# A change to a kernel

A Trainium2 kernel in Tile for eight cores. Each change is traced through the code before it is run; then its result is given, and at the end why.

## The inputs

From the reference program:

~~~python
D_MODEL = 1024
BATCH = 1
SEQ = 512
DEPTH = 2
GROUP_WIDTH = D_MODEL // 4
N_GROUP_HEADS = 4
HEAD_DIM = GROUP_WIDTH // N_GROUP_HEADS
SC_KERNEL = 3
CF_KERNEL = 31
FFN_KERNEL = 3
MOBA_BLOCK = 256
MOBA_TOPK = 3
QUERY_BLOCK = 128
ROPE_THETA = 500000.0
ROPE_DIM = HEAD_DIM // 4
MLA_Q_RANK = 3 * GROUP_WIDTH // 2
MLA_KV_RANK = GROUP_WIDTH // 2
MLA_NOPE_DIM = HEAD_DIM
MLA_ROPE_DIM = HEAD_DIM // 2
MLA_V_DIM = HEAD_DIM
D_FF = ((8 * D_MODEL // 3 + 127) // 128) * 128
EPS = 1e-6
NEG = -1e30
SC_COLS = 3 * GROUP_WIDTH
CF_COLS = 2 * GROUP_WIDTH
MOBA_COLS = 3 * GROUP_WIDTH
MLA_COLS = MLA_Q_RANK + MLA_KV_RANK + MLA_ROPE_DIM
IN_COLS = SC_COLS + CF_COLS + MOBA_COLS + MLA_COLS
SPLITS = (SC_COLS, SC_COLS + CF_COLS, SC_COLS + CF_COLS + MOBA_COLS)
MIX_WIDTH = 4 * GROUP_WIDTH
kernel_name = "hybrid_parallel_conv_moba_mla_block"
_drawn_inputs = setup_float32
def setup_float32(seed: int = 0) -> dict:
    key = jax.random.key(0)
    ks = jax.random.split(key, 20)
    f32 = jnp.float32
    def nrm(k, shape, scale):
        return jax.random.normal(k, shape, f32) * scale
    def gain(k, shape):
        return 1.0 + 0.02 * jax.random.normal(k, shape, f32)
    L = DEPTH
    return {
        "x": jax.random.normal(ks[0], (BATCH, SEQ, D_MODEL), f32),
        "norm_mix_pre": gain(ks[1], (L, D_MODEL)),
        "norm_mix_post": gain(ks[2], (L, D_MODEL)),
        "norm_ffn_pre": gain(ks[3], (L, D_MODEL)),
        "norm_ffn_post": gain(ks[4], (L, D_MODEL)),
        "w_in": nrm(ks[5], (L, D_MODEL, IN_COLS), D_MODEL ** -0.5),
        "conv_a": nrm(ks[6], (L, SC_KERNEL, GROUP_WIDTH), SC_KERNEL ** -0.5),
        "conv_b": nrm(ks[7], (L, CF_KERNEL, GROUP_WIDTH), CF_KERNEL ** -0.5),
        "conv_b_bias": nrm(ks[8], (L, GROUP_WIDTH), 0.01),
        "ln_b_gain": gain(ks[9], (L, GROUP_WIDTH)),
        "ln_b_bias": nrm(ks[10], (L, GROUP_WIDTH), 0.01),
        "mla_q_norm": gain(ks[11], (L, MLA_Q_RANK)),
        "mla_kv_norm": gain(ks[12], (L, MLA_KV_RANK)),
        "w_uq": nrm(ks[13], (L, MLA_Q_RANK, N_GROUP_HEADS * (MLA_NOPE_DIM + MLA_ROPE_DIM)), MLA_Q_RANK ** -0.5),
        "w_ukv": nrm(ks[14], (L, MLA_KV_RANK, N_GROUP_HEADS * (MLA_NOPE_DIM + MLA_V_DIM)), MLA_KV_RANK ** -0.5),
        "w_out": nrm(ks[15], (L, MIX_WIDTH, D_MODEL), MIX_WIDTH ** -0.5),
        "w_ffn_up": nrm(ks[16], (L, D_MODEL, 2 * D_FF), D_MODEL ** -0.5),
        "conv_ffn": nrm(ks[17], (L, FFN_KERNEL, 2 * D_FF), FFN_KERNEL ** -0.5),
        "w_ffn_down": nrm(ks[18], (L, D_FF, D_MODEL), D_FF ** -0.5),
    }
def setup_float32(seed=0):
    import zlib
    import numpy as np
    out = dict(_drawn_inputs(seed))
    spreads = {}
    factors = {'norm_ffn_post': 3.274,
     'conv_b_bias': 4.33,
     'ln_b_gain': 10.462,
     'ln_b_bias': 35.045,
     'mla_q_norm': 8.0,
     'mla_kv_norm': 8.0}
    for name, (base, spread) in spreads.items():
        noise = np.random.default_rng([zlib.crc32(name.encode()), seed]).standard_normal(out[name].shape)
        drawn = base * np.exp(spread * noise) if base else spread * noise
        out[name] = __import__('jax').numpy.asarray(drawn.astype(out[name].dtype))
    for name, factor in factors.items():
        out[name] = (out[name] * factor).astype(out[name].dtype)
    return out
def setup_inputs():
    return {k: jnp.asarray(v).astype(jnp.bfloat16) for k, v in setup_float32(0).items()}
~~~

## The kernel

This version passes the check below. Parts that the changes do not touch are left out, as marked.

~~~python
import numpy as np
import ml_dtypes
from concourse import bass, mybir
BF = mybir.dt.bfloat16
F32 = mybir.dt.float32
F16 = mybir.dt.float16
ALU = mybir.AluOpType
ACT = mybir.ActivationFunctionType
AX = mybir.AxisListType
G8 = [list(range(8))]
ALLX = ("core_a", "core_b", "hbm")
HEADX = ("core_a", "core_b")
D = 1024
S = 512
# ... lines 15 to 28 left out
def _tables():
    def ropes(dim):
        inv = 1.0 / (THETA ** (np.arange(0, dim, 2, dtype=np.float32) / np.float32(dim)))
        ang = np.arange(S, dtype=np.float32)[:, None] * inv[None, :].astype(np.float32)
# ... lines 33 to 35 left out
    cosk = np.ones((64, S), np.float32)
    sink = np.zeros((64, S), np.float32)
# ... lines 38 to 44 left out
    rows = np.arange(S).reshape(8, 2, 32)
# ... lines 46 to 48 left out
    mr = np.stack([mla[:, 64 * c : 64 * c + 64] for c in range(8)])
# ... lines 50 to 58 left out
    kt = np.concatenate([cosk, sink, rot], axis=1)
    tf = np.concatenate([np.broadcast_to(kt[None], (8, 64, 1088)), cq, mq, mr], axis=2)
    tm = np.concatenate([np.stack(mt), np.stack(mq2)], axis=2)
    return dict(
        tf=np.ascontiguousarray(tf).astype(np.float16),
        tm=np.ascontiguousarray(tm).astype(ml_dtypes.bfloat16),
    )
def kernel(tc, ins, outs):
    nc = tc.nc
    V, A, P, T = nc.vector, nc.scalar, nc.gpsimd, nc.tensor
# ... lines 69 to 71 left out
    with es:
        es.enter_context(tc.manual_schedule())
        cst = es.enter_context(tc.sbuf_pool(name="cst", bufs=1))
        wk = es.enter_context(tc.sbuf_pool(name="wk", bufs=1))
        rot2 = es.enter_context(tc.sbuf_pool(name="rot2", bufs=2))
# ... lines 77 to 80 left out
        def mmt(shape=(128, 512), dt=F32, name="mm"):
            return pmm.tile(list(shape), dt, name=name, tag="mm")
# ... lines 83 to 89 left out
        pidS = nc.sync.partition_id()
# ... lines 91 to 95 left out
        dr = {k: nc.inline_tensor(v, name="tab_" + k) for k, v in tb.items()}
# ... lines 97 to 103 left out
        ident = cst.tile([128, 128], BF, name="ident")
        P.memset(ident[:], 0.0)
        P.affine_select(out=ident[:], in_=ident[:], compare_op=ALU.not_equal, fill=1.0, base=0,
# ... lines 107 to 110 left out
        cc0 = es0.enter_context(tc.collective(replica_groups=G8, shared_outs=[xg0[0][:], xg0[1][:], rg0[:]], sems=3))
# ... lines 112 to 119 left out
        A.preload_act_table_set("natural_log_exp_and_others")
# ... lines 121 to 125 left out
        V.tensor_tensor(out=cen[:], in0=ident[:], in1=nJ[:], op=ALU.add)
        nid = cst.tile([128, 128], BF, name="nid")
        V.tensor_scalar(nid[:], ident[:], -1.0, None, ALU.mult)
# ... lines 129 to 133 left out
        for l in range(L):
            w = {}
            w["T"] = cst.tile([128, 8, 3, 128], BF, name=f"wT{l}")
            w["M"] = cst.tile([128, 8, 576], BF, name=f"wM{l}")
            w["UQ"] = cst.tile([128, 3, 128], BF, name=f"wUQ{l}")
            w["UKV"] = cst.tile([128, 128], BF, name=f"wUKV{l}")
# ... lines 140 to 143 left out
        hS = pidS // 2
        def gate(dst, src):
            P.tensor_copy(dst, src)
# ... lines 147 to 150 left out
        def load_t(l, t):
# ... lines 152 to 157 left out
            for c0, n, off, st in sp[t]:
                nc.sync.dma_start(
                    out=W[l]["T"][:, :, t, c0 : c0 + n],
                    in_=wi[:, :, bass.ds((pidS if st == 32 else hS) * st + off, n)],
                )
        def load_u(l):
            w = W[l]
            nc.sync.dma_start(out=w["UQ"][:, :, 0:96], in_=ins["w_uq"][l, :, :].rearrange("(k p) n -> p k n", p=128))
            nc.sync.dma_start(out=w["UKV"][:], in_=ins["w_ukv"][l, :, :])
# ... lines 167 to 181 left out
            nc.sync.dma_start(out=w["O"][64:128, 4:8, :], in_=wo[768:1024, :].rearrange("(h p) n -> p h n", p=64))
        def load_up(l):
            w = W[l]
            wu = ins["w_ffn_up"][l, :, :].rearrange("(k p) n -> p k n", p=128)
            nc.sync.dma_start(out=w["U"][:, :, 0:352], in_=wu[:, :, bass.ds(pidS * 352, 352)])
            nc.sync.dma_start(out=w["U"][:, :, 352:704], in_=wu[:, :, bass.ds(pidS * 352 + 2816, 352)])
        def load_down(l):
            w = W[l]
            wd = ins["w_ffn_down"][l, :, :]
            nc.sync.dma_start(out=w["D"][:, 0:2, :], in_=wd[0:256, :].rearrange("(t p) n -> p t n", p=128))
            nc.sync.dma_start(out=w["D"][0:96, 2, :], in_=wd[256:352, :])
        tabf = cst.tile([128, 1920], F16, name="tabf")
        tabm = cst.tile([128, 320], BF, name="tabm")
        def load_tabf():
            nc.sync.dma_start(out=tabf[64:128, :], in_=dr["tf"][bass.ds(pidS, 1), :, :].rearrange("a p f -> (a p) f"))
# ... lines 197 to 206 stand in the diff
            T.transpose(out=xtp[:, k, :], in_=xin[:, 128 * k : 128 * k + 128], identity=ident[0:64, 0:64])
        colsN = cst.tile([128, 16], F32, name="colsN")
        tp = smt([128, 16], BF, name="tpn")
        T.transpose(out=tp[:], in_=stN[:], identity=ident[0:16, 0:16])
        V.tensor_copy(colsN[:], tp[:])
        colsQ = cst.tile([128, 8], F32, name="colsQ")
        identh = cst.tile([128, 128], F16, name="identh")
        colsB = cst.tile([128, 48], F32, name="colsB")
        def gcol(n, l):
            t, o = (colsN, 8 * l) if n == 0 else (colsB, 16 * (n - 1) + 8 * l)
            return t[:, o : o + 8].unsqueeze(2).to_broadcast([128, 8, 64])
        xs = rot2.tile([128, 8, 64], BF, name="xs", tag="xs")
        for h in range(2):
            hs = slice(4 * h, 4 * h + 4)
            V.tensor_tensor(out=xs[:, hs, :], in0=xtp[:, hs, :], in1=gcol(0, 0)[:, hs, :], op=ALU.mult)
            inc0 = cc0.remote_dma_broadcast_einops(
                xg0[h][:], xs[:, hs, :].rearrange("p k m -> p (k m)"), remote_sem=cc0.sems[h], repeat="R p f -> S p R f")
        gate(W[0]["T"][0:1, 0, 1, 0:1], xs[0:1, 0, 0:1])
        load_t(0, 1)
        load_t(0, 0)
        load_tabf()
        for n, nm in enumerate(["norm_mix_post", "norm_ffn_pre", "norm_ffn_post"]):
            nc.gpsimd.dma_start(out=stB[16 * n : 16 * n + 16, :],
                                in_=ins[nm][:, :].rearrange("l (k p) -> (l k) p", p=128))
# ... lines 231 to 236 stand in the diff
            tp = smt([128, 8], BF, name="tpq")
            T.transpose(out=tp[:], in_=stQ[:], identity=ident[0:8, 0:8])
            V.tensor_copy(colsQ[:], tp[:])
            tp = smt([64, 70], BF, name="tpa")
            T.transpose(out=tp[:], in_=stA[:], identity=ident[0:70, 0:70])
            V.tensor_copy(colsA[:], tp[:])
            V.memset(colsC[96:128, :, 7:8], 0.0)
            for j in range(4):
# ... lines 245 to 250 stand in the diff
            V.tensor_copy(stL2[:].rearrange("q b (r p) -> q b r p", r=8), stL[:].rearrange("q (r b p) -> q b r p", r=8, b=2))
            tp = smt([128, 2, 4], BF, name="tpl")
            for b in range(2):
                T.transpose(out=tp[:, b, :], in_=stL2[:, b, :], identity=ident[0:4, 0:4])
            V.tensor_copy(colsL[:], tp[:])
            tf = smt([128, 3, 12], BF, name="tpf")
            for t in range(3):
                kt_ = 128 if t < 2 else 96
                T.transpose(out=tf[0:kt_, t, :], in_=stF[:, 128 * t : 128 * t + kt_], identity=ident[0:12, 0:12])
            V.tensor_copy(colsF[:, 0:2, :], tf[:, 0:2, :])
            V.tensor_copy(colsF[0:96, 2, :], tf[0:96, 2, :])
            tp = smt([128, 48], BF, name="tpb")
            T.transpose(out=tp[:], in_=stB[:], identity=ident[0:48, 0:48])
            V.tensor_copy(colsB[:], tp[:])
        Dg = []
# ... lines 266 to 286 stand in the diff
        U = [cst.tile([128, 514], F16, name=f"U{i}") for i in range(6)]
        Vm = cst.tile([128, 4, 128], BF, name="Vm")
        VM = cst.tile([128, 4, 128], BF, name="VM")
        for j in range(4):
            V.tensor_copy(id4[32 * j : 32 * j + 32, :], ident[32 * j : 32 * j + 32, 32 * j : 32 * j + 32])
        def prep_pads():
            P.memset(Vm[:, :, 64:128], 1.0)
            P.memset(VM[:, :, 0:64], 1.0)
            P.memset(W[0]["T"][:, :, 2, 96:128], 0.0)
            P.memset(W[1]["T"][:, :, 2, 96:128], 0.0)
            for u in U:
                P.memset(u[:, 0:2], 0.0)
        wsc = pwm.tile([128, 512], F32, name="wsc")
        def warm(n, cols=128):
            for _ in range(n):
                T.matmul(out=wsc[:, 0:cols], lhsT=ident[:], rhs=ones[:, 0:cols], start=True, stop=True)
# ... lines 303 to 305 left out
        def rstd_of(dst, ps, n):
            ln = rot2.tile([128, 64], F32, name="ln", tag="ln")
            A.activation(out=ln[:], in_=ps, func=ACT.Ln, scale=1.0 / n, bias=epsc[:])
            A.activation(out=dst, in_=ln[:], func=ACT.Exp, scale=-0.5)
        def bc(r):
            return r.unsqueeze(1).to_broadcast([128, 8, 64])
        class RstdX:
            def __init__(s, x):
                s.x = x
                s.sq = rot2.tile([128, 8, 64], BF, name="sq", tag="sq")
            def square(s, h):
                hs = slice(4 * h, 4 * h + 4)
                A.activation(out=s.sq[:, hs, :], in_=s.x[:, hs, :], func=ACT.Square)
# ... lines 319 to 324 left out
            def rstd(s):
                r = rot2.tile([128, 64], F32, name="r", tag="r")
                rstd_of(r[:], s.ps[:], 1024)
                return r
        def post(x, yps, n, l, nxt, v):
            H = [slice(0, 4), slice(4, 8)]
            sq = rot2.tile([128, 8, 64], BF, name="sq", tag="sq")
            ps = smt([128, 3, 64])
            yg = wk.tile([128, 8, 64], F32, name="yg", tag="yg")
            xa = x
            if nxt is not None:
# ... lines 336 to 338 left out
                y2 = wk.tile([128, 8, 64], BF, name="y2", tag="E1")
            for h in range(2):
                A.activation(out=sq[:, H[h], :], in_=yps[h], func=ACT.Square)
                V.tensor_tensor(out=yg[:, H[h], :], in0=yps[h], in1=gcol(n, l)[:, H[h], :], op=ALU.mult)
                if nxt is not None:
                    P.tensor_tensor(out=xy[:, H[h], :], in0=x[:, H[h], :], in1=yg[:, H[h], :], op=ALU.mult)
            warm(5)
            colsum(sq, range(0, 4), ps[:, 0, :], 8)
            warm(3)
            colsum(sq, range(4, 8), ps[:, 0, :], 8)
            r = rot2.tile([128, 64], F32, name="r", tag="r")
            rstd_of(r[:], ps[:, 0, :], 1024)
            xs = rot2.tile([128, 8, 64], F16 if nxt == (0, 1) else BF, name="xs", tag="xs")
            if nxt is None:
                for h in range(2):
                    V.tensor_tensor(out=yg[:, H[h], :], in0=yg[:, H[h], :], in1=bc(r[:])[:, H[h], :], op=ALU.mult)
                    V.tensor_tensor(out=xs[:, H[h], :], in0=xa[:, H[h], :], in1=yg[:, H[h], :], op=ALU.add)
                return None, xs, None, None
            yn = wk.tile([128, 8, 64], F32, name="yn", tag="xgm1" if nxt[0] else "xgf1")
            for h in range(2):
                A.activation(out=y2[:, H[h], :], in_=yg[:, H[h], :], func=ACT.Square)
                V.tensor_tensor(out=yn[:, H[h], :], in0=yg[:, H[h], :], in1=gcol(*nxt)[:, H[h], :], op=ALU.mult)
            warm(4)
            colsum(xy, range(8), ps[:, 1, :], 8)
            colsum(y2, range(8), ps[:, 2, :], 8)
            for h in range(2):
                V.tensor_tensor(out=yn[:, H[h], :], in0=yn[:, H[h], :], in1=bc(r[:])[:, H[h], :], op=ALU.mult)
                V.tensor_tensor(out=xs[:, H[h], :], in0=xa[:, H[h], :], in1=yn[:, H[h], :], op=ALU.add)
            vn = rot2.tile([128, 64], F32, name="v", tag="v")
            V.tensor_tensor(out=vn[:], in0=ps[:, 2, :], in1=r[:], op=ALU.mult)
            V.scalar_tensor_tensor(out=vn[:], in0=ps[:, 1, :], scalar=2.0, in1=vn[:], op0=ALU.mult, op1=ALU.add)
            V.tensor_tensor(out=vn[:], in0=vn[:], in1=r[:], op=ALU.mult)
            V.scalar_tensor_tensor(out=vn[:], in0=vn[:], scalar=0.0, in1=v[:], op0=ALU.add, op1=ALU.add)
            rn = rot2.tile([128, 64], F32, name="rn", tag="rn")
            rstd_of(rn[:], vn[:], 1024)
            xn = rot2.tile([128, 8, 64], F32, name="x", tag="x")
            def update():
                V.tensor_tensor(out=yg[:], in0=yg[:], in1=bc(r[:]), op=ALU.mult)
                V.tensor_tensor(out=xn[:], in0=x[:], in1=yg[:], op=ALU.add)
            return (xn, update), xs, vn, rn
        def gather_x(xs, r, nm, dt=BF):
            xg = [wk.tile([128, 8, 256], dt, name=f"xg{nm}{h}", tag=f"xg{nm}{h}") for h in range(2)]
            rg = wk.tile([128, 8, 64], F32, name=f"rg{nm}", tag=f"rg{nm}")
            with tc.collective(replica_groups=G8, shared_outs=[xg[0][:], xg[1][:], rg[:]], sems=3) as cc:
                for h in range(2):
                    inc = cc.remote_dma_broadcast_einops(
                        xg[h][:], xs[:, 4 * h : 4 * h + 4, :].rearrange("p k m -> p (k m)"),
                        remote_sem=cc.sems[h], repeat="R p f -> S p R f")
                inc2 = cc.remote_dma_broadcast_einops(rg[:], r[:], remote_sem=cc.sems[2], repeat="R p f -> S p R f")
                for h in range(2):
                    cc.wait_inc(cc.sems[h], inc, acquire=[xg[h][:]])
                cc.wait_inc(cc.sems[2], inc2, acquire=[rg[:]])
# ... lines 391 to 394 left out
        class Attn:
            def __init__(s, qT, kT, Vt, scale, Y2, ob, rc):
                s.qT, s.kT, s.Vt, s.scale, s.Y2, s.ob = qT, kT, Vt, scale, Y2, ob
# ... lines 398 to 400 left out
            def smax(s, t):
                N = 256 * (t + 1)
                sp = mmt(name="sp")
                T.matmul(out=sp[:, 0:N], lhsT=s.qT[:, 128 * t : 128 * t + 128], rhs=s.kT[:, 0:N], start=True, stop=False)
                T.matmul(out=sp[:, N - 256 : N], lhsT=ident[:], rhs=mskS, start=False, stop=True)
                m = rot2.tile([128, 1], F32, name="mx", tag="mx")
                V.reduce_max(out=m[:], in_=sp[:, 0:N], axis=AX.X)
                A.activation(out=s.diag[:, t, :], in_=nid[:], func=ACT.Copy, scale=m[:])
            def probs(s, gi):
                g = ((0, 1), (2, 3))[gi]
                st = mmt(name="st")
                g0 = offs[g[0]]
                for kb in g:
                    q0 = 64 * kb
                    o0 = offs[kb] - g0
                    n = 256 - q0
                    T.matmul(out=st[:, o0 : o0 + n], lhsT=s.kT[:, 128 * kb : 128 * kb + 128], rhs=s.qT[:, q0:256], start=(kb == g[0]), stop=False, skip_group_check=True)
                    T.matmul(out=st[:, o0 : o0 + 64], lhsT=ident[:], rhs=mskT, start=False, stop=False, skip_group_check=True)
                dd = s.diag[:].rearrange("p a b -> p (a b)")
                for kb in g:
                    q0 = 64 * kb
                    o0 = offs[kb] - g0
                    n = 256 - q0
                    T.matmul(out=st[:, o0 : o0 + n], lhsT=ones[:], rhs=dd[:, q0:256], start=False, stop=True, skip_group_check=True)
                n = sum(256 - 64 * kb for kb in g)
                A.activation(out=s.pT[:, g0 : g0 + n], in_=st[:, 0:n], func=ACT.Exp, scale=float(s.scale))
            def pv(s):
                s.ov = mmt((128, 256), name="ov")
                for kb in range(4):
                    q0 = 64 * kb
                    T.matmul(out=s.ov[:, q0:256], lhsT=s.Vt[:, kb, :], rhs=s.pT[:, offs[kb] : offs[kb] + 256 - q0],
                             start=(kb == 0), stop=(kb == 3))
            def norm(s):
                ob, db = s.ob, 64 - s.ob
                rc = s.rc[ob : ob + 64, :]
                A.activation(out=rc, in_=s.ov[db : db + 64, :], func=ACT.Ln)
                A.activation(out=rc, in_=rc, func=ACT.Exp, scale=-1.0)
                V.tensor_tensor(out=s.Y2[ob : ob + 64, :], in0=s.ov[ob : ob + 64, :], in1=rc, op=ALU.mult)
        def own(ap):
            return ap.rearrange("p (s h i) -> p s h i", s=8, h=2)[:, :, bass.ds(parV, 1), :]
        def ownA(ap):
            return ap.rearrange("p (s h i) -> p s h i", s=8, h=2)[:, :, bass.ds(parA, 1), :]
        def own256(ap):
            return ap.rearrange("p (s o i) -> p s o i", s=8, o=1)
        def mixer(x, xs, v, r, l):
            w = W[l]
            if l:
                x, update = x
            zm = pac.tile([128, 512], F32, name="zm", tag="ac0")[:, 0:320].rearrange("p (j m) -> p j m", j=5)
            csq = wk.tile([128, 4, 64], BF, name="csq")
            zps = mmt((128, 2, 64), name="zps")
            Ep = {}
            def proj(t, ks):
                if t not in Ep:
                    Ep[t] = mmt()
                for k in ks:
                    T.matmul(out=Ep[t][:].rearrange("p (r m) -> p r m", r=8), lhsT=w["T"][:, k, t, :], rhs=xk(xg, k), start=(k == 0), stop=(k == 7))
            def evict(t):
                e = wk.tile([128, 512], F16, name=f"E{t}", tag=f"E{t}")
                V.tensor_tensor(out=e[:], in0=Ep[t][:], in1=rgf, op=ALU.mult)
                return e
            def own_down(hx):
                for j in (4, 0, 1, 2, 3):
                    for k in range(8):
                        if j < 4:
                            T.matmul(out=zm[:, j, :], lhsT=w["M"][:, k, 128 * j : 128 * j + 128], rhs=hx[:, k, :], start=(k == 0), stop=(k == 7))
                        else:
                            T.matmul(out=zm[64:128, 4, :], lhsT=w["M"][:, k, 512:576], rhs=hx[:, k, :], start=(k == 0), stop=(k == 7))
            def zsum():
                for k in range(3):
                    T.matmul(out=zps[:, 0, :], lhsT=ones[:], rhs=csq[:, k, :], start=(k == 0), stop=(k == 2))
                T.matmul(out=zps[:, 1, :], lhsT=ones[:], rhs=csq[:, 3, :], start=True, stop=True)
            zg = wk.tile([128, 4, 64], F32, name="zg")
            k1 = wk.tile([128, 64], F32, name="k1")
# ... lines 475 to 484 stand in the diff
                xgf = wk.tile([128, 8, 64], F32, name="xgf", tag="yg")
                V.tensor_tensor(out=xgf[:], in0=x[:], in1=gcol(0, l), op=ALU.mult)
                xg, rg = xg0, rg0
                rgf = rg[:].rearrange("p r m -> p (r m)")
                h16 = wk.tile([128, 8, 64], F16, name="h16")
                for h in range(2):
                    hs = slice(4 * h, 4 * h + 4)
                    V.tensor_tensor(out=h16[:, hs, :], in0=xgf[:, hs, :], in1=bc(r[:])[:, hs, :], op=ALU.mult)
# ... lines 493 to 502 stand in the diff
                A.activation(out=lnq[:, 0, :], in_=zps[:, 0, :], func=ACT.Ln, scale=1.0 / 384, bias=epsc[:])
                A.activation(out=lnq[:, 1, :], in_=zps[:, 1, :], func=ACT.Ln, scale=1.0 / 128, bias=epsc[:])
            else:
                xg, rg = gather_x(xs, r, "m", F16)
                rgf = rg[:].rearrange("p r m -> p (r m)")
                own_down(xs)
                A.activation(out=csq[:], in_=zm[:, 0:4, :], func=ACT.Square)
                proj(1, range(0, 4))
                zsum()
                proj(1, range(4, 8))
                zgain()
                ms = wk.tile([128, 2, 64], F32, name="ms")
                for i, n in enumerate((384, 128)):
                    V.scalar_tensor_tensor(out=ms[:, i, :], in0=v[:], scalar=n * EPS / 1024, in1=zps[:, i, :], op0=ALU.mult, op1=ALU.add)
                    A.activation(out=lnq[:, i, :], in_=ms[:, i, :], func=ACT.Ln, scale=1.0 / n, bias=eps2[:])
                V.tensor_tensor(out=k1[64:96, :], in0=k1[64:96, :], in1=k2[64:96, :], op=ALU.add)
                V.tensor_tensor(out=kr[64:96, :], in0=k1[64:96, :], in1=r[64:96, :], op=ALU.mult)
            A.activation(out=rq[:], in_=lnq[:], func=ACT.Exp, scale=-0.5)
            m1 = wk.tile([128, 4, 64], F16, name="m1")
# ... lines 522 to 580 stand in the diff
            A.copy(out=own256(QM[0:64, :]), in_=ownA(qp[0:64, :]))
# ... lines 582 to 601 stand in the diff
            Y1b = wk.tile([64, 512], F16, name="Y1b")
            A.activation(out=Y1b[32:64, :], in_=cp2[32:64, :], func=ACT.Identity, bias=colsA[32:64, 68 + l : 69 + l])
            y1b = wk.tile([128, 2, 64], F16, name="y1b")
            with tc.collective(replica_groups=G8, shared_outs=[y1b[:]], sems=1) as cc:
                i1 = cc.remote_dma_broadcast_einops(y1b[:], Y1b[32:64, :], remote_sem=cc.sems[0], rearrange="R (a p) (S m) -> S (R p) a m", sizes=dict(a=2))
# ... lines 607 to 645 stand in the diff
                V.scalar_tensor_tensor(out=xz[:, a, :], in0=xc[:, a, :], scalar=colsL[:, a, l : l + 1], in1=rl[:], op0=ALU.mult, op1=ALU.mult)
# ... lines 647 to 655 stand in the diff
                cc.wait_inc(cc.sems[0], i1, acquire=[y2g[:]])
            A.activation(out=tl[:], in_=tl[:], func=ACT.Ln, bias=1.0)
            A.activation(out=tl[:], in_=tl[:], func=ACT.Exp, scale=-1.0)
            yb = wk.tile([128, 2, 64], F16, name="yb")
            V.tensor_tensor(out=yb[:], in0=xz[:], in1=tl[:], op=ALU.mult)
            yps = acc2("yps")
            def wo(kk, j, rhs):
                T.matmul(out=yps[j // 4][:, j % 4, :], lhsT=w["O"][:, kk, 128 * j : 128 * j + 128], rhs=rhs,
                         start=(kk == 0 and j % 4 == 0), stop=(kk == 7), skip_group_check=True)
            for kk in range(2):
                for j in range(8):
                    wo(kk, j, y1g[:, kk, :])
            warm(16)
            for kk in (2, 3):
                for j in range(8):
# ... lines 671 to 675 left out
        def ffn(x, xs, v, r, l):
            w = W[l]
            x, update = x
            order = [3, 0, 4, 1, 5, 2]
            ups = {}
            def up_mm(i, ks):
                half, t = divmod(i, 3)
                kt_ = 128 if t < 2 else 96
                if i not in ups:
                    ups[i] = mmt()
                c0 = 352 * half + 128 * t
                for k in ks:
                    T.matmul(out=ups[i][0:kt_, :].rearrange("p (r m) -> p r m", r=8), lhsT=w["U"][:, k, c0 : c0 + kt_], rhs=xk(xg, k), start=(k == 0), stop=(k == 7))
            xg, rg = gather_x(xs, r, "f")
            A.preload_act_table_set("silu_and_others")
            warm(30)
            rgf = rg[:].rearrange("p r m -> p (r m)")
            gate(w["D"][0:1, 0, 0:1], xg[0][0:1, 0, 0:1])
            load_down(l)
            if l == 0:
                load_m(1)
                for t in (1, 0, 2):
                    load_t(1, t)
# ... lines 699 to 705 stand in the diff
            cvs = {}
            def up(i):
                kt_ = 128 if i % 3 < 2 else 96
                up_mm(i, range(8))
                V.tensor_tensor(out=U[i][0:kt_, 2:514], in0=ups[i][0:kt_, :], in1=rgf[0:kt_, :], op=ALU.mult)
# ... lines 711 to 722 stand in the diff
                        V.scalar_tensor_tensor(out=cp[0:kt_, :], in0=U[i][0:kt_, tap : tap + 512], scalar=col(tap), in1=cp[0:kt_, :], op0=ALU.mult, op1=ALU.add)
                    cvs[i] = cp
                if half == 0:
                    tgs[t] = rot2.tile([128, 512], F16, name="tg", tag="tg")
                    A.activation(out=tgs[t][0:kt_, :], in_=cp[0:kt_, :], func=ACT.Silu)
            def glu(t):
                kt_ = 128 if t < 2 else 96
# ... lines 730 to 742 stand in the diff
            fps = acc2("fps")
            dps = {}
            def down(j, ts):
                if j not in dps:
                    dps[j] = mmt(name="dp")
                for t in ts:
# ... lines 749 to 755 stand in the diff
            down(2, (0, 1))
            down(3, (0, 1))
            if l == 0:
                rot_in(1)
                rot_uq(1)
            incs = []
            with tc.collective(replica_groups=G8, shared_outs=[p[:] for p in pg], sems=len(PJ)) as cc:
                for i, p in enumerate(PJ):
                    for jj, j in enumerate(p):
                        down(j, (2,) if j < 4 else (0, 1, 2))
                        if j % 2:
                            V.tensor_copy(PT[i][:, jj, :], dps[j][:])
                        else:
                            A.copy(out=PT[i][:, jj, :], in_=dps[j][:])
                    incs.append(cc.remote_dma_broadcast_einops(pg[i][:], PT[i][:], remote_sem=cc.sems[i], rearrange="R p j (S m) -> S p R j m"))
                for i in range(len(PJ)):
                    cc.wait_inc(cc.sems[i], incs[i], acquire=[pg[i][:]])
            for i, p in enumerate(PJ):
                h, o = divmod(p[0], 4)
                if i in (2, 3):
                    warm(5)
                for R in range(8):
                    T.matmul(out=fps[h][:, o : o + len(p), :], lhsT=ident[:], rhs=pg[i][:, R, :, :],
                             start=(o == 0 and R == 0), stop=(R == 7), skip_group_check=True)
# ... lines 780 to 783 left out
        warm(34)
# ... lines 785 to 787 left out
        inc1 = cc0.remote_dma_broadcast_einops(rg0[:], r0[:], remote_sem=cc0.sems[2], repeat="R p f -> S p R f")
# ... lines 789 to 791 left out
        nc.sync.dma_start(out=tabm[:], in_=dr["tm"][bass.ds(pidS, 1), :, :].rearrange("a p f -> (a p) f"))
        cf = ins["conv_ffn"][:, :, :].rearrange("l t n -> (l t) n")
        for half in range(2):
            nc.sync.dma_start(out=stF[6 * half : 6 * half + 6, :], in_=cf[:, bass.ds(pidS * 352 + 2816 * half, 352)])
        nc.sync.dma_start(out=stL[0:2, :], in_=ins["ln_b_gain"][:, :])
        nc.sync.dma_start(out=stL[2:4, :], in_=ins["ln_b_bias"][:, :])
        for h in range(2):
            cc0.wait_inc(cc0.sems[h], inc0, acquire=[xg0[h][:]])
        cc0.wait_inc(cc0.sems[2], inc1, acquire=[rg0[:]])
# ... lines 801 to 807 left out
        for k in range(8):
            T.transpose(out=ops[k // 4][:, 128 * (k % 4) : 128 * (k % 4) + 128], in_=xs[:, k, :], identity=ident[:])
        V.tensor_copy(orow[:, 0:512], ops[0][:])
        A.copy(out=orow[:, 512:1024], in_=ops[1][:])
        ogs = [wk.tile([64, 8, 256], BF, name=f"og{i}", tag=f"xg{'mf'[i // 2]}{i % 2}") for i in range(4)]
        with tc.collective(replica_groups=G8, shared_outs=[o[:] for o in ogs], sems=4) as cc:
            for i in range(4):
                i1 = cc.remote_dma_broadcast_einops(ogs[i][:], orow[:, 256 * i : 256 * i + 256], remote_sem=cc.sems[i], repeat="R p f -> S p R f")
            for i in range(4):
                cc.wait_inc(cc.sems[i], i1, acquire=[ogs[i][:]])
        for i in range(4):
            nc.sync.dma_start(out=out[0, :, 256 * i : 256 * i + 256].rearrange("(r p) c -> p r c", p=64), in_=ogs[i][:])
~~~

## The check

Each version is built for the chip and then run in the instruction-level simulator with its race detector on. The run must end, and the outputs must be finite and agree with the reference within bounds. A version can fail by a data race, a semaphore race, a deadlock, NaN or inf, wrong values, a read of memory that it has not written, or a refusal by the build. The simulator fills memory that was never written with NaN and refuses most reads of bytes that still belong to an earlier tile. Tile gives a tile its slot at its first write; tiles of one tag take their slots in the order in which the code first writes them, while other ready work may be reordered; a deadlock over slots is found when the kernel is built. The race detector takes semaphore waits and drains, with what follows from them, as order. Queue order serves between TensorE's matmuls and transposes, except in the row-tile case below; on another engine it does not order a compute instruction's write after an earlier compute instruction's read, whatever the distance. It also counts as data races, when nothing orders them, two engines on one PSUM bank and 32-partition quadrant, reads included; two matmuls from different row tiles of one tiling mode into one bank and quadrant; and two Pool instructions in which different Q7 cores both read or both write the same 16 partitions, the cores being counted from each operand's start partition. A wait on an engine's compute instruction covers its earlier compute instructions. Most reads of SBUF or PSUM bytes last written under another tensor's name are refused, padding included.

## Change 1, to the kernel above

~~~diff
--- before.py
+++ after.py
@@ -197,10 +197,12 @@
         kt = tabf[:, 0:1088]
         cq = tabf[:, 1088:1600]
         mq = tabf[:, 1600:1856]
-        mr = tabf[:, 1856:1920]
         mskT = tabm[:, 0:64]
         mskS = tabm[:, 64:320]
         load_m(0)
+        mrt = cst.tile([128, 64], F16, name="mrt")
+        mr = mrt
+        nc.sync.dma_start(out=mrt[64:128, :], in_=dr["tf"][bass.ds(pidS, 1), :, 1856:1920].rearrange("a p f -> (a p) f"))
         x = rot2.tile([128, 8, 64], F32, name="x", tag="x")
         xtp = pac.tile([128, 8, 64], BF, name="xtp", tag="ac0")
         for k in range(8):
@@ -231,6 +233,7 @@
         V.tensor_copy(x[:], xtp[:])
         colsA = cst.tile([64, 70], F32, name="colsA")
         colsC = cst.tile([128, 2, 8], F32, name="colsC")
+        colsD = cst.tile([128, 6], F32, name="colsD")
         colsF = cst.tile([128, 3, 12], F32, name="colsF")
         colsL = cst.tile([128, 2, 4], F32, name="colsL")
         def prep_colsA():
@@ -245,6 +248,7 @@
                 n = 8 if j < 3 else 7
                 V.tensor_copy(colsC[32 * j : 32 * j + 32, :, 0:n],
                               colsA[0:32, 6:68].rearrange("p (l t) -> p l t", l=2)[:, :, j : j + 4 * (n - 1) + 1 : 4])
+            V.tensor_copy(colsD[64:96, :], colsA[0:32, 0:6])
             V.tensor_copy(identh[:], ident[:])
         def prep_late():
             stL2 = cst.tile([4, 2, 128], BF, name="stL2")
@@ -266,21 +270,18 @@
         for l in range(L):
             Dg.append(dict(
                 ff=cst.tile([128, 9, 128], BF, name=f"dff{l}"),
-                ca=cst.tile([32, 3, 32], BF, name=f"dca{l}"),
-                cb=cst.tile([128, 8, 32], BF, name=f"dcb{l}"),
+                                cb=cst.tile([128, 8, 32], BF, name=f"dcb{l}"),
             ))
         id4 = cst.tile([128, 32], BF, name="id4")
         def prep_conv(l, E):
-            for tap in range(3):
-                E.tensor_scalar(Dg[l]["ca"][:, tap, :], ident[0:32, 0:32], colsA[0:32, 3 * l + tap : 1 + 3 * l + tap], None, ALU.mult)
             for m in range(8):
                 E.tensor_scalar(Dg[l]["cb"][:, m, :], id4[:], colsC[:, l, m : m + 1], None, ALU.mult)
         def prep_ff(l, t):
             kt_ = 128 if t < 2 else 96
             for tap in range(3):
                 A.activation(out=Dg[l]["ff"][0:kt_, 3 * t + tap, 0:kt_], in_=ident[0:kt_, 0:kt_], func=ACT.Copy, scale=colsF[0:kt_, t, 3 * l + tap : 3 * l + tap + 1])
-        vpad = cst.tile([32, 514], F16, name="vpad")
-        V.memset(vpad[:, 0:2], 0.0)
+        vpad = cst.tile([128, 514], F16, name="vpad")
+        V.memset(vpad[64:96, 0:2], 0.0)
         ush = cst.tile([128, 544], F16, name="ush")
         V.memset(ush[:, 0:32], 0.0)
         V.memset(ush[:, 512:544], 0.0)
@@ -475,10 +476,10 @@
             k2 = wk.tile([128, 64], F32, name="k2")
             kr = wk.tile([128, 64], F16, name="kr")
             def zgain():
+                V.tensor_tensor(out=zg[:, 0:3, :], in0=zm[:, 0:3, :], in1=colsQ[:, 3 * l : 3 * l + 3].unsqueeze(2).to_broadcast([128, 3, 64]), op=ALU.mult)
+                V.tensor_scalar(zg[:, 3, :], zm[:, 3, :], colsQ[:, 6 + l : 7 + l], None, ALU.mult)
                 V.tensor_tensor(out=k1[64:96, :], in0=zm[64:96, 4, :], in1=mr[64:96, :], op=ALU.mult)
                 V.tensor_tensor(out=k2[64:96, :], in0=zm[96:128, 4, :], in1=mr[96:128, :], op=ALU.mult)
-                V.tensor_tensor(out=zg[:, 0:3, :], in0=zm[:, 0:3, :], in1=colsQ[:, 3 * l : 3 * l + 3].unsqueeze(2).to_broadcast([128, 3, 64]), op=ALU.mult)
-                V.tensor_scalar(zg[:, 3, :], zm[:, 3, :], colsQ[:, 6 + l : 7 + l], None, ALU.mult)
             lnq = wk.tile([128, 2, 64], F32, name="lnq")
             rq = wk.tile([128, 2, 64], F32, name="rq")
             if l == 0:
@@ -493,10 +494,9 @@
                 rot_in(0)
                 prep_colsA()
                 prep_conv(0, V)
-                warm(10)
                 own_down(h16)
                 A.activation(out=csq[:], in_=zm[:, 0:4, :], func=ACT.Square)
-                warm(6)
+                proj(1, range(0, 4))
                 zsum()
                 zgain()
                 V.tensor_tensor(out=kr[64:96, :], in0=k1[64:96, :], in1=k2[64:96, :], op=ALU.add)
@@ -522,59 +522,58 @@
             V.tensor_tensor(out=m1[:, 3, :], in0=zg[:, 3, :], in1=rq[:, 1, :], op=ALU.mult)
             V.tensor_tensor(out=m1[:, 0:3, :], in0=zg[:, 0:3, :], in1=rq[:, 0, :].unsqueeze(1).to_broadcast([128, 3, 64]), op=ALU.mult)
             if l == 0:
-                proj(1, range(8))
-            else:
-                update()
+                proj(1, range(4, 8))
             proj(0, range(8))
             mg = wk.tile([128, 8, 192], F16, name="mg")
             mkv = wk.tile([128, 512], F16, name="mkv")
             kg = wk.tile([128, 512], F16, name="kg")
+            kT = wk.tile([128, 512], F16, name="kT", tag="kT")
+            th = wk.tile([128, 512], F32, name="th", tag="PT0")
+            gl = wk.tile([64, 512], F16, name="gl")
             with tc.collective(replica_groups=G8, shared_outs=[mg[:], mkv[:], kg[64:96, :]], sems=1) as cc:
                 i1 = cc.remote_dma_broadcast_einops(kg[64:96, :], kr[64:96, :], remote_sem=cc.sems[0], repeat="R p m -> S p (R m)")
                 i1 += cc.remote_dma_broadcast_einops(mkv[:], m1[:, 3, :], remote_sem=cc.sems[0], repeat="R p m -> S p (R m)")
                 i1 += cc.remote_dma_broadcast_einops(mg[:], m1[:, 0:3, :].rearrange("p k m -> p (k m)"), remote_sem=cc.sems[0], repeat="R p f -> S p R f")
+                E2 = evict(1)
+                V.tensor_scalar(gl[32:64, :], E2[32:64, :], -40.0, None, ALU.max)
+                P.tensor_tensor(out=kT[64:128, :], in0=E2[64:128, :], in1=kt[64:128, 0:512], op=ALU.mult)
                 cc.wait_inc(cc.sems[0], i1, acquire=[mg[:], mkv[:], kg[64:96, :]])
+            A.activation(out=th[32:64, :], in_=gl[32:64, :], func=ACT.Exp, scale=-1.0)
+            A.activation(out=th[32:64, :], in_=th[32:64, :], func=ACT.Ln, bias=1.0)
+            A.activation(out=th[32:64, :], in_=th[32:64, :], func=ACT.Exp, scale=-1.0)
             if l == 0:
-                prep_pads()
                 rot_uq(0)
                 gate(w["O"][0:1, 0, 0:1], mkv[0:1, 0:1])
                 load_out(0)
-            E2 = evict(1)
-            th = wk.tile([128, 512], F32, name="th", tag="yg")
-            gl = wk.tile([64, 512], F16, name="gl")
-            V.tensor_scalar(gl[32:64, :], E2[32:64, :], -40.0, None, ALU.max)
-            A.activation(out=th[32:64, :], in_=gl[32:64, :], func=ACT.Exp, scale=-1.0)
-            A.activation(out=th[32:64, :], in_=th[32:64, :], func=ACT.Ln, bias=1.0)
-            A.activation(out=th[32:64, :], in_=th[32:64, :], func=ACT.Exp, scale=-1.0)
             E1 = evict(0)
+            P.tensor_tensor(out=ush[0:32, 30:542], in0=E1[32:64, :], in1=th[32:64, :], op=ALU.mult)
+            P.tensor_tensor(out=vpad[64:96, 2:514], in0=E1[0:32, :], in1=E2[0:32, :], op=ALU.mult)
+            if l == 0:
+                prep_pads()
             rk = mmt(name="rk")
             T.matmul(out=rk[64:128, :], lhsT=kt[64:128, 1024:1088], rhs=E2[64:128, :], start=True, stop=True)
             proj(2, range(8))
             rq_ = mmt(name="rqp")
             T.matmul(out=rq_[64:128, :], lhsT=kt[64:128, 1024:1088], rhs=E1[64:128, :], start=True, stop=True)
             t2 = wk.tile([128, 512], BF, name="t2", tag="t2")
-            kT = wk.tile([128, 512], F16, name="kT", tag="kT")
-            V.tensor_tensor(out=kT[64:128, :], in0=E2[64:128, :], in1=kt[64:128, 0:512], op=ALU.mult)
             V.tensor_tensor(out=t2[64:128, :], in0=rk[64:128, :], in1=kt[64:128, 512:1024], op=ALU.mult)
             V.tensor_tensor(out=kT[64:128, :], in0=kT[64:128, :], in1=t2[64:128, :], op=ALU.add)
-            V.tensor_tensor(out=ush[0:32, 30:542], in0=E1[32:64, :], in1=th[32:64, :], op=ALU.mult)
-            for j in range(1, 4):
-                if j == 3:
-                    V.tensor_copy(ush[32 * j : 32 * j + 32, 30 - j : 542 - j], ush[0:32, 30:542])
-                else:
-                    A.copy(out=ush[32 * j : 32 * j + 32, 30 - j : 542 - j], in_=ush[0:32, 30:542])
             q2 = wk.tile([128, 256], BF, name="q2")
             qT = wk.tile([128, 256], F16, name="qT")
             V.tensor_tensor(out=own256(qT[64:128, :]), in0=own(E1[64:128, :]), in1=own256(cq[64:128, 0:256]), op=ALU.mult)
+            for j in (2, 3):
+                V.tensor_copy(ush[32 * j : 32 * j + 32, 30 - j : 542 - j], ush[0:32, 30:542])
+            A.copy(out=ush[32:64, 29:541], in_=ush[0:32, 30:542])
             V.tensor_tensor(out=own256(q2[64:128, :]), in0=own(rq_[64:128, :]), in1=own256(cq[64:128, 256:512]), op=ALU.mult)
             V.tensor_tensor(out=qT[64:128, :], in0=qT[64:128, :], in1=q2[64:128, :], op=ALU.add)
-            E3 = evict(2)
             qp = mmt(name="qp")
             for j in range(3):
                 T.matmul(out=qp[:].rearrange("p (r m) -> p r m", r=8), lhsT=w["UQ"][:, j, :], rhs=mg[:, :, 64 * j : 64 * j + 64], start=(j == 0), stop=(j == 2))
             kp = mmt(name="kp")
             T.matmul(out=kp[0:64, :], lhsT=w["UKV"][:, 0:64], rhs=mkv[:], start=True, stop=True)
-            A.copy(out=kg[0:64, :], in_=kp[0:64, :])
+            vp2 = mmt((128, 4, 64), name="vp2")
+            for kb in range(4):
+                T.matmul(out=vp2[:, kb, :], lhsT=mkv[:, 128 * kb : 128 * kb + 128], rhs=w["UKV"][:, 64:128], start=True, stop=True)
             QM = wk.tile([96, 256], F16, name="QM")
             u1 = wk.tile([128, 256], F32, name="u1")
             u2 = wk.tile([128, 256], F32, name="u2")
@@ -582,20 +581,17 @@
             V.tensor_tensor(out=own256(u1[64:96, :]), in0=own(qp[64:96, :]), in1=own256(mq[64:96, :]), op=ALU.mult)
             V.tensor_tensor(out=own256(u2[64:96, :]), in0=own(qp[96:128, :]), in1=own256(mq[96:128, :]), op=ALU.mult)
             V.tensor_tensor(out=QM[64:96, :], in0=u1[64:96, :], in1=u2[64:96, :], op=ALU.add)
-            vp2 = mmt((128, 4, 64), name="vp2")
-            for kb in range(4):
-                T.matmul(out=vp2[:, kb, :], lhsT=mkv[:, 128 * kb : 128 * kb + 128], rhs=w["UKV"][:, 64:128], start=True, stop=True)
-            vp = mmt((128, 4, 64), F16, name="vp")
-            for kb in range(4):
-                T.transpose(out=vp[:, kb, :], in_=E3[0:64, 128 * kb : 128 * kb + 128], identity=identh[0:64, 0:64])
+            A.copy(out=kg[0:64, :], in_=kp[0:64, :])
             A.copy(out=VM[:, :, 64:128], in_=vp2[:])
-            A.copy(out=Vm[:, :, 0:64], in_=vp[:])
             Y2 = wk.tile([128, 256], F16, name="Y2")
             rc = wk.tile([128, 256], F32, name="rc")
             ma = Attn(qT[64:128, :], kT[64:128, :], Vm, 64 ** -0.5, Y2, 0, rc)
             ml = Attn(QM[0:96, :], kg[0:96, :], VM, 96 ** -0.5, Y2, 64, rc)
             ma.smax(0)
             ma.smax(1)
+            ml.smax(0)
+            ml.smax(1)
+            E3 = evict(2)
             cp2 = mmt(name="cp2")
             for m in range(8):
                 T.matmul(out=cp2[32:64, :], lhsT=Dg[l]["cb"][:, m, :], rhs=ush[:, 4 * m : 4 * m + 512], start=(m == 0), stop=(m == 7))
@@ -607,39 +603,45 @@
                 cc.wait_inc(cc.sems[0], i1, acquire=[y1b[:]])
             gate(w["U"][0:1, 0, 0:1], Y1b[32:33, 0:1])
             load_up(l)
-            ml.smax(0)
-            ml.smax(1)
             if l == 0:
                 prep_late()
+            vp = mmt((128, 4, 64), F16, name="vp")
+            for kb in range(4):
+                T.transpose(out=vp[:, kb, :], in_=E3[0:64, 128 * kb : 128 * kb + 128], identity=identh[0:64, 0:64])
+            A.copy(out=Vm[:, :, 0:64], in_=vp[:])
+            cA = wk.tile([128, 512], F16, name="cA", tag="t2")
+            V.tensor_scalar(cA[64:96, :], vpad[64:96, 0:512], colsD[64:96, 3 * l : 3 * l + 1], None, ALU.mult)
+            for tap in (1, 2):
+                V.scalar_tensor_tensor(out=cA[64:96, :], in0=vpad[64:96, tap : tap + 512], scalar=colsD[64:96, 3 * l + tap : 3 * l + tap + 1],
+                                       in1=cA[64:96, :], op0=ALU.mult, op1=ALU.add)
+            Y1 = wk.tile([32, 512], F16, name="Y1")
+            V.tensor_tensor(out=Y1[:], in0=cA[64:96, :], in1=E3[64:96, :], op=ALU.mult)
+            y1g = wk.tile([128, 2, 64], F16, name="y1g")
+            with tc.collective(replica_groups=G8, shared_outs=[y1g[:]], sems=1) as cc:
+                i1 = cc.remote_dma_broadcast_einops(y1g[:], Y1[:], remote_sem=cc.sems[0], rearrange="R (a p) (S m) -> S (R p) a m", sizes=dict(a=2))
+                cc.wait_inc(cc.sems[0], i1, acquire=[y1g[:]])
             ma.probs(0)
             ma.probs(1)
-            V.tensor_tensor(out=vpad[:, 2:514], in0=E1[0:32, :], in1=E2[0:32, :], op=ALU.mult)
-            warm(4)
             ml.probs(0)
             ml.probs(1)
-            ma.pv()
+            if l:
+                update()
             xcp = smt([128, 3, 64], name="xcp")
             xc = xcp[:, 0:2, :]
             lps = xcp[:, 2, :]
+            ma.pv()
             for a in range(2):
                 for b in range(2):
                     T.matmul(out=xc[:, a, :], lhsT=(cen if a == b else nJ)[:], rhs=y1b[:, b, :], start=(b == 0), stop=(b == 1))
             xq = wk.tile([128, 2, 64], BF, name="xq")
             A.activation(out=xq[:], in_=xc, func=ACT.Square)
-            Y1 = wk.tile([32, 512], F16, name="Y1")
-            cp = mmt(name="cp")
-            for tap in range(3):
-                T.matmul(out=cp[64:96, :], lhsT=Dg[l]["ca"][:, tap, :], rhs=vpad[:, tap : tap + 512], start=(tap == 0), stop=(tap == 2))
-            V.tensor_tensor(out=Y1[0:32, :], in0=cp[64:96, :], in1=E3[64:96, :], op=ALU.mult)
+            ml.pv()
             for a in range(2):
                 T.matmul(out=lps, lhsT=ones[:], rhs=xq[:, a, :], start=(a == 0), stop=(a == 1))
-            y1g = wk.tile([128, 2, 64], F16, name="y1g")
-            with tc.collective(replica_groups=G8, shared_outs=[y1g[:]], sems=1) as cc:
-                i1 = cc.remote_dma_broadcast_einops(y1g[:], Y1[:], remote_sem=cc.sems[0], rearrange="R (a p) (S m) -> S (R p) a m", sizes=dict(a=2))
-                cc.wait_inc(cc.sems[0], i1, acquire=[y1g[:]])
-            ml.pv()
+            ma.norm()
             rl = wk.tile([128, 64], F32, name="rl")
             rstd_of(rl[:], lps, 256)
+            ml.norm()
             xz = wk.tile([128, 2, 64], F32, name="xz")
             tl = wk.tile([128, 2, 64], F32, name="tl")
             for a in range(2):
@@ -647,9 +649,7 @@
             for a in range(2):
                 V.tensor_scalar(xz[:, a, :], xz[:, a, :], colsL[:, a, 2 + l : 3 + l], None, ALU.add)
             V.tensor_scalar(tl[:], xz[:], -40.0, None, ALU.max)
-            ma.norm()
             A.activation(out=tl[:], in_=tl[:], func=ACT.Exp, scale=-1.0)
-            ml.norm()
             y2g = wk.tile([128, 8, 32], F16, name="y2g")
             with tc.collective(replica_groups=G8, shared_outs=[y2g[:]], sems=1) as cc:
                 i1 = cc.remote_dma_broadcast_einops(y2g[:], Y2[:], remote_sem=cc.sems[0], rearrange="R p (S i) -> S p R i")
@@ -699,7 +699,7 @@
                 load_u(1)
                 load_out(1)
                 prep_conv(1, V)
-                for t in range(3):
+                for t in (1, 2):
                     prep_ff(0, t)
             act = wk.tile([128, 3, 512], BF, name="act")
             tgs = {}
@@ -711,12 +711,12 @@
             def conv(i):
                 half, t = divmod(i, 3)
                 kt_ = 128 if t < 2 else 96
-                if half == 0:
+                if i in (1, 2):
                     cp = mmt(name="cps")
                     for tap in range(3):
                         T.matmul(out=cp[0:kt_, :], lhsT=Dg[l]["ff"][0:kt_, 3 * t + tap, 0:kt_], rhs=U[i][0:kt_, tap : tap + 512], start=(tap == 0), stop=(tap == 2))
                 else:
-                    cp = rot2.tile([128, 512], F16, name=f"cv{half}", tag=f"cv{half}")
+                    cp = rot2.tile([128, 512], F16, name="cv1", tag="cv1") if half else wk.tile([128, 512], F16, name="cv0", tag="E2")
                     col = lambda tap: colsF[0:kt_, t, 6 * half + 3 * l + tap : 1 + 6 * half + 3 * l + tap]
                     V.tensor_scalar(cp[0:kt_, :], U[i][0:kt_, 0:512], col(0), None, ALU.mult)
                     for tap in (1, 2):
@@ -730,13 +730,19 @@
                 V.tensor_tensor(out=act[0:kt_, t, :], in0=tgs[t][0:kt_, :], in1=cvs[t + 3][0:kt_, :], op=ALU.mult)
             update()
             up(order[0])
+            conv(order[0])
             for n in range(1, 6):
                 up(order[n])
-                conv(order[n - 1])
-                if l == 0 and n < 4:
+                if order[n] != 1 and order[n] != 2:
+                    conv(order[n])
+                if n == 4:
+                    conv(1)
+                if l == 0 and n in (2, 3):
                     prep_ff(1, n - 1)
-                if n in (2, 4):
-                    glu((n - 2) // 2)
+                if n == 2:
+                    glu(0)
+                if n == 4:
+                    glu(1)
             PJ = [[0, 1], [2, 3], [4, 5], [6], [7]]
             pg = [wk.tile([128, 8, len(p), 64], BF, name=f"pg{i}") for i, p in enumerate(PJ)]
             PT = [wk.tile([128, len(p), 512], BF, name=f"PT{i}", tag=f"PT{i % 2}" if i < 3 else ("kT" if i == 3 else "t2")) for i, p in enumerate(PJ)]
@@ -749,7 +755,7 @@
                     kt_ = 128 if t < 2 else 96
                     T.matmul(out=dps[j][:], lhsT=w["D"][0:kt_, t, 128 * j : 128 * j + 128], rhs=act[0:kt_, t, :], start=(t == 0), stop=(t == 2))
             down(0, (0, 1))
-            conv(order[5])
+            conv(2)
             glu(2)
             A.preload_act_table_set("natural_log_exp_and_others")
             down(1, (0, 1))
~~~

### Trace

1. Hunks in order.
- `mr` becomes a `cst` tile `mrt`, filled by its own DMA on partitions 64:128.
- `colsD` [128,6] is new, filled in `prep_colsA` on 64:96.
- `ca` goes. `vpad` grows to 128 partitions and lives on 64:96.
- `zgain` is reordered. `proj(1, 0..3)` moves ahead of `zsum` for l=0.
- Mixer: `kT`, `th`, `gl` are allocated earlier and `th` takes tag `PT0`. The `kT`, `ush` and `vpad` products move to Pool, `prep_pads` moves after them, `evict(2)` and `vp` move later, and `vp2` moves earlier.
- The short conv moves from TensorE to `cA` (tag `t2`) on VectorE, its collective earlier. `update()` and both `norm` calls move.
- FFN: `prep_ff` for t=1,2 only; `conv(0)` goes to VectorE with `cv0` on tag `E2`; the loop is reordered.

2. `mrt`: the table is (8,64,1920), so `[bass.ds(pidS, 1), :, 1856:1920]` gives 64 x 64, matching `mrt[64:128, :]`. Readers use `mr[64:96, :]` and `mr[96:128, :]`, all written. k1 pairs `zm[64:96, 4, :]` with 64:96, k2 pairs 96:128 with 96:128: equal quadrants.

3. `colsD[64:96, :]` comes from `colsA[0:32, 0:6]`, whose six columns are taps 3l+tap. It is a one-input copy, and `prep_colsA()` runs in the l=0 mixer before `cA`. `vpad[64:96, 0:2]` is zeroed and 2:514 is written by Pool; the taps read 0:512, 1:513, 2:514. Every byte read has a writer. `cA`, `vpad`, `colsD` and `E3` inputs all start at 64, so VectorE's two-input quadrant condition is met. No remaining printed line uses `ca`.

4. Does the late `evict(2)` deadlock the `mm` slots? The pool size is left out, but four `dp` tiles (0 to 3) are alive together in code that passes, so there are at least four. `ac0`, `ac1`, `wsc` and the small tag take at least four of the eight banks, leaving at most four, hence four. In the passing code dp0, cps, dp1, dp2, dp3 reach a fifth first write while dp0 is still needed, so a released slot is taken rather than a strict rotation.
- First writes now: Ep1, zps, Ep0, rk, Ep2, rqp, qp, kp, vp2, sp and so on. Ep2 stays held.
- At vp2 the others are rqp, qp, kp. rqp is freed by the q2 product, which waits on nothing later on TensorE.
- The first sp takes qp's slot after QM, u1, u2. The next ones take kp's and vp2's after `A.copy` into kg and VM, both ahead of the diag activations.
- After four smax calls `evict(2)` frees Ep2, then cp2, vp, st and ov follow. No cycle appears.

5. Shared tags. `th` is 512 x 4 = 2048 bytes, and PT0 is 2 x 512 x 2 = 2048. `th` is last read by the `ush` product, before PT0's first write. `cA` follows t2, whose last reader is the `kT` add; PT4 follows `cA`. `cv0` follows E2, last read in the mixer. `yg` has no tenant between `post` and the late `update()`, since `th` left that tag; `xn` is next needed by the mixer's own `post`. The rotating `r` and old `x` have two slots and no new allocation intervenes for l=1. These close.

6. FFN by hand with order 3,0,4,1,5,2. up 3, conv 3; n=1: up 0, conv 0; n=2: up 4, conv 4, glu 0; n=3: up 1; n=4: up 5, conv 5, conv 1, glu 1; n=5: up 2; later conv 2, glu 2. The third `cv1` (i=5) reuses the slot of i=3, read by glu 0 at n=2. `prep_ff` builds t=1,2 for layer 0 and, at n=2 and 3, for layer 1, matching `i in (1, 2)`. Closed.

7. The Pool products now start away from partition 0. Cores are counted from each operand's start:
- `kT[64:128]`: cores 0,1,2,3 write 64-79, 80-95, 96-111, 112-127, and read the same groups.
- `ush[0:32]`: cores 0,1 write 0-31 and read 32-63.
- `vpad[64:96]`: cores 0,1 write 64-79 and 80-95 and read 0-31.
Among themselves, does any group see two cores? Group 64-79 is written by core 0 in both `kT` and `vpad`, 80-95 by core 1 in both. The reads do not overlap. These three agree.

8. Next on the same queue for l=0 stands `prep_pads()`, moved to directly after the `vpad` product. `P.memset(Vm[:, :, 64:128], 1.0)` starts at 0 on 128 partitions, so core 4 writes 64-79 and core 5 writes 80-95. `vpad` has core 0 and core 1 writing those groups. That is two Pool instructions in which different cores write the same 16 partitions. Is there a wait between? The memset touches only `Vm`, never written before, and shares no bytes with `vpad`, `ush` or `kT`, so no data dependency asks for one. The Trainium skill's GPSIMD page states that a core starts instruction N+1 once its share of N is done, and that consecutive Pool instructions are no barrier. Cores 4 and 5 have no share of the 32-partition `vpad` product, so they may begin the memset at once.

9. Could an earlier wait cover `kT` against the memset? The `ush` product waits on `th` and E1, the gate on `mkv`; the `th` chain comes from `gl` on VectorE, not from `kT`. Nothing printed waits for `kT` before the memset. The `vpad` pair is adjacent, so no intermediate instruction could cover it at all. Before the change `prep_pads` preceded these products, and they ran on VectorE.

10. Is layer 1 exposed too? `prep_pads` is l=0 only. The full-width `xy` products come after VectorE has read `vpad` in `cA`, so their wait on VectorE covers those products. Only the l=0 pair stays open.

11. Weighing: slots, tags, writers and quadrants hold. The fault met first is the unordered pair `vpad` product and `Vm` memset, with `kT` against the memset beside it. The remaining doubt is whether the builder puts a wait between Pool instructions over disjoint bytes, which no printed line shows. The forecast is a data race report in the first mixer.

Verdict before the run: it fails with a data race (chance of passing: 36 in 100).

### Result

The version passed the check.

## Why change 1 passed

A near version was refused by the build:

~~~text
ValueError: Not enough space for pool "rot2" with 16.0625 kb per partition, max_allocated=0 in MemoryType.SB. There was 15.90625 kb per partition left
Pool allocated at kernel.py:85
~~~

From that version to this one:

~~~diff
--- before.py
+++ after.py
@@ -717,5 +717,5 @@
                         T.matmul(out=cp[0:kt_, :], lhsT=Dg[l]["ff"][0:kt_, 3 * t + tap, 0:kt_], rhs=U[i][0:kt_, tap : tap + 512], start=(tap == 0), stop=(tap == 2))
                 else:
-                    cp = rot2.tile([128, 512], F16, name=f"cv{half}", tag=f"cv{half}")
+                    cp = rot2.tile([128, 512], F16, name="cv1", tag="cv1") if half else wk.tile([128, 512], F16, name="cv0", tag="E2")
                     col = lambda tap: colsF[0:kt_, t, 6 * half + 3 * l + tap : 1 + 6 * half + 3 * l + tap]
                     V.tensor_scalar(cp[0:kt_, :], U[i][0:kt_, 0:512], col(0), None, ALU.mult)
~~~

The easiest place to break is SBUF space. Moving `conv(0)` from PSUM to VectorE needs a [128, 512] F16 result, 1 KiB per partition. The code before had only `cv1` in `rot2`, because `half == 0` took `mmt`. The near version's `tag=f"cv{half}"` adds a second tag, `cv0`, at two buffers: 2 KiB. Its message wants 16.0625 KiB with 15.90625 left, 160 bytes short. `wk.tile([128, 512], F16, name="cv0", tag="E2")` removes those 2 KiB, leaving `rot2` at 14.0625. It adds nothing to `wk`, whose `E2` slot already holds a [128, 512] F16 tile. The rule, that tiles of one tag share slots, is Tile's; the limit is the message's.

Sharing is sound: each layer writes tag `E2` once in the mixer, by `E3 = evict(2)`, whose readers are the `vp` transposes and the `Y1` product there (the variable `E2` is `evict(1)`, on tag `E1`), then `cv0` once in `ffn`, read by `Silu` before the next `evict(2)`.

The Pool pair (`vpad` product, `Vm` memset) raised no report. A wait set by Tile, which sets the waits between this kernel's Pool compute instructions, is likely; no run shows it.

The trace in hindsight. Step 8 went wrong in what it drew from "shares no bytes" and "so no data dependency asks for one"; that no bytes are shared is true. It assumed that a wait between Pool instructions can come only from shared bytes, and turned the skill's "no barrier" into a missing wait. The skill states the chip's hazard, not what Tile emits. The printed passing code gave a hint: `gate(w["U"][0:1, 0, 0:1], Y1b[32:33, 0:1])` reads partitions 32 to 47 on core 0, and the later full-width `xy` product reads them on core 2, with no shared bytes and no printed wait between. Testing the suspicion against that pair would have weakened it. By the trace's own rule that pair was open too, so step 10's "Only the l=0 pair stays open" was wrong as well, and step 9's "no intermediate instruction could cover it at all" left out a wait on the memset itself; step 11's forecast rests on these. The core counts of step 7 hold.

Step 5 checked only the lifetime of `cv0` on `E2`; no step asked why the tile leaves `rot2`, where the near version fails. The printed growth elsewhere is small: `mrt` 128 and `colsD` 24 bytes, against 384 freed by two `ca` tiles, before padding.

To carry over. When a result moves from PSUM to an SBUF tile, count its tag times the pool's `bufs`, and check that a reused tag's old readers come first. Under Tile, different Q7 cores on the same partitions do not by themselves show that a wait is missing.
